# A change to a kernel

A Trainium2 kernel in Tile. Each change is traced through the code before it is run; then its result is given, and at the end why.

## The inputs

From the reference program:

~~~python
D_MODEL = 1024
BATCH = 1
SEQ = 1024
DEPTH = 1
DEC_BATCH = 8
DEC_SEQ = 8
PAST_LEN = 8192
PAGE_SIZE = 128
D_MIX = D_MODEL
A_HEADS = 4
A_WIDTH = D_MIX // 4
A_HEAD_DIM = A_WIDTH // A_HEADS
CHUNK = 128
B_WIDTH = D_MIX // 4
CONV_B = 3
C_WIDTH = D_MIX // 2
SSM_HEAD_DIM = 64
SSM_HEADS = C_WIDTH // SSM_HEAD_DIM
SSM_GROUPS = 2
SSM_HPG = SSM_HEADS // SSM_GROUPS
D_STATE = 128
CONV_C = 4
SSD_CHUNK = 128
SSM_CONV_DIM = C_WIDTH + 2 * SSM_GROUPS * D_STATE
D_FF = 4 * D_MODEL
EPS = 1e-5
D_IN = 2 * A_WIDTH + 3 * B_WIDTH + C_WIDTH + SSM_CONV_DIM + SSM_HEADS
kernel_name = "hybrid_chunkmlp_shortconv_ssd_decoder_step"
_drawn_inputs = setup_inputs
def setup_inputs(seed: int = 0) -> dict:
    key = jax.random.key(seed)
    ks = jax.random.split(key, 24)
    nrm = lambda k, shape, s: jax.random.normal(k, shape, jnp.float32) * s
    dt0 = jnp.exp(jax.random.uniform(ks[10], (DEPTH, SSM_HEADS), jnp.float32)
                  * (np.log(0.1) - np.log(0.001)) + np.log(0.001))
    return {
        "x_prompt": nrm(ks[0], (BATCH, SEQ, D_MODEL), 1.0),
        "x_sample": nrm(ks[1], (DEC_BATCH, DEC_SEQ, D_MODEL), 1.0),
        "state_conv": nrm(ks[2], (DEPTH, DEC_BATCH, CONV_B - 1, B_WIDTH), 0.5),
        "state_ssm_conv": nrm(ks[3], (DEPTH, DEC_BATCH, CONV_C - 1, SSM_CONV_DIM), 1.0),
        "state_ssm": nrm(ks[4], (DEPTH, DEC_BATCH, SSM_HEADS, SSM_HEAD_DIM, D_STATE), 0.1),
        "norm1": 1.0 + nrm(ks[5], (DEPTH, D_MODEL), 0.02),
        "w_in": nrm(ks[6], (DEPTH, D_MODEL, D_IN), D_MODEL ** -0.5),
        "w_s": nrm(ks[7], (DEPTH, A_HEADS, CHUNK, CHUNK), CHUNK ** -0.5),
        "b_s": nrm(ks[8], (DEPTH, A_HEADS, CHUNK), 0.1),
        "conv_w": nrm(ks[9], (DEPTH, CONV_B, B_WIDTH), CONV_B ** -0.5),
        "ssm_conv_w": nrm(ks[11], (DEPTH, CONV_C, SSM_CONV_DIM), CONV_C ** -0.5),
        "ssm_conv_b": nrm(ks[12], (DEPTH, SSM_CONV_DIM), 0.02),
        "dt_bias": dt0 + jnp.log(-jnp.expm1(-dt0)),
        "a_log": jnp.log(jax.random.uniform(ks[13], (DEPTH, SSM_HEADS), jnp.float32, 1.0, 16.0)),
        "d_skip": 1.0 + nrm(ks[14], (DEPTH, SSM_HEADS), 0.02),
        "ssm_norm": 1.0 + nrm(ks[15], (DEPTH, C_WIDTH), 0.02),
        "w_out": nrm(ks[16], (DEPTH, D_MIX, D_MODEL), D_MIX ** -0.5),
        "norm2": 1.0 + nrm(ks[17], (DEPTH, D_MODEL), 0.02),
        "w_ff1": nrm(ks[18], (DEPTH, D_MODEL, D_FF), D_MODEL ** -0.5),
        "w_ff2": nrm(ks[19], (DEPTH, D_FF, D_MODEL), D_FF ** -0.5),
        "final_norm": 1.0 + nrm(ks[20], (D_MODEL,), 0.02),
    }
def setup_inputs(seed=0):
    import zlib
    import numpy as np
    out = dict(_drawn_inputs(seed))
    spreads = {}
    factors = {'d_skip': 5.107, 'ssm_norm': 4.669, 'norm2': 3.635, 'final_norm': 8.776, 'b_s': 5.525}
    for name, (base, spread) in spreads.items():
        noise = np.random.default_rng([zlib.crc32(name.encode()), seed]).standard_normal(out[name].shape)
        drawn = base * np.exp(spread * noise) if base else spread * noise
        out[name] = __import__('jax').numpy.asarray(drawn.astype(out[name].dtype))
    for name, factor in factors.items():
        out[name] = (out[name] * factor).astype(out[name].dtype)
    return out
~~~

## The kernel

This version passes the check below. Parts that the changes do not touch are left out, as marked.

~~~python
import itertools
from contextlib import ExitStack
import concourse.bass as bass
import concourse.tile as tile
from concourse import mybir
F32 = mybir.dt.float32
F32R = mybir.dt.float32r
BF16 = mybir.dt.bfloat16
AF = mybir.ActivationFunctionType
ALU = mybir.AluOpType
PSUM = bass.MemoryType.PSUM
DRAM = bass.MemoryType.DRAM
P = 128
D = 1024
KT = D // P
SEQ = 1024
NB = 8
NJ = 8
TS = NB * NJ
T = SEQ + TS
L = 128
NC = SEQ // L
# ... lines 23 to 26 left out
CH = ((0, 364), (364, 364), (728, 360))
# ... lines 28 to 41 left out
def _layout():
    o = 0
    for name, n in (("g1", 8), ("wdt", 64), ("eps", 1), ("ones", 128), ("dtb", 8), ("alog", 8), ("sconvw", 32),
                    ("sconvb", 8), ("ident", 128), ("tri", 128), ("btri", 64), ("btrid", 64),
                    ("bones", 64), ("bmask", 8), ("mask4", 4), ("cmask", 120), ("eye64", 64), ("eye2", 8), ("sst", 192),
# ... lines 47 to 61 left out
def body(nc, tc, I, O):
    ctx = ExitStack()
    V, S, G, PE, SY = nc.vector, nc.scalar, nc.gpsimd, nc.tensor, nc.sync
# ... lines 65 to 72 left out
    big = bigp.tile([P, KT * 2 * T], F32R, name="big")
    def C(name):
        o, n = PCOLS[name]
        return cp[:, o:o + n]
# ... lines 77 to 80 left out
    def split_w(st, cuts=(0, 1024), pool=None):
        w = (pool or whlp).tile([P, 2, 1024], F32R, name="whl")
        for a, b in zip(cuts, cuts[1:]):
            S.copy(out=w[:, 0, a:b], in_=st[:, a:b])
            V.tensor_tensor(out=w[:, 1, a:b], in0=st[:, a:b], in1=w[:, 0, a:b].bitcast(F32),
                            op=ALU.subtract)
        return w
    w_plan = [I["w_in"][f] for f in W_IN_ORDER] + [I["w_out"][f] for f in range(KT)] * 2
    w_st, w_sp = {}, {}
    w_pos = [0]
    def w_load(i):
        if i < len(w_plan) and i not in w_st:
            w_st[i] = load_w(w_plan[i])
    def w_split(i):
        if i < len(w_plan) and i not in w_sp:
            w_sp[i] = split_w(w_st[i], HC if i == 0 else (0, 1024))
    def next_w():
        i = w_pos[0]
        w_pos[0] += 1
        w_load(i)
        w_split(i)
        w_load(i + 1)
        w_split(i + 1)
        w_load(i + 2)
        return w_sp[i]
    def mm3(ps, w, k, xt, c0, n, start, stop):
        hi, lo = w[:, 0, k * P:(k + 1) * P], w[:, 1, k * P:(k + 1) * P]
        xh, xl = xt[:, 0, c0:c0 + n], xt[:, 1, c0:c0 + n]
        PE.matmul(ps[:, :n], hi, xh, start=start, stop=False)
        PE.matmul(ps[:, :n], lo, xh, start=False, stop=False)
        PE.matmul(ps[:, :n], hi, xl, start=False, stop=stop)
    def gemm_units(w, xts, ks, evac, hooks=(), first=None):
        for c, (c0, n) in enumerate(CH):
            ps = first if first is not None and c == 0 else gp.tile([P, 512], F32, name="gps", tag="g")
            for i, k in enumerate(ks):
                mm3(ps, w, k, xts[k], c0, n, i == 0, i == len(ks) - 1)
            if c < len(hooks):
                hooks[c]()
            evac(c, ps)
            yield
    def gemm(w, xts, ks, evac, hooks=(), first=None):
        for _ in gemm_units(w, xts, ks, evac, hooks, first):
            pass
    def gemm_k_outer(w, xts, ks, evac):
        pss = [gp.tile([P, 512], F32, name="gps", tag="g") for _ in CH]
        for i, k in enumerate(ks):
            for ps, (c0, n) in zip(pss, CH):
                mm3(ps, w, k, xts[k], c0, n, i == 0, i == len(ks) - 1)
        for c, ps in enumerate(pss):
            evac(c, ps)
    def rms_scale(psums, tp, ttag, ss, dst, nfeat, parts=True):
        if parts:
            hi = tp.tile([P, T], F32R, name="rhi", tag=ttag)
            lo = tp.tile([P, T], F32R, name="rlo", tag=ttag)
            S.copy(out=hi, in_=ss)
            V.tensor_tensor(out=lo, in0=ss, in1=hi.bitcast(F32), op=ALU.subtract)
            for ps, (c0, n) in zip(psums, CH):
                PE.matmul(ps[:, :n], ones, hi[:, c0:c0 + n], start=True, stop=False)
                PE.matmul(ps[:, :n], ones, lo[:, c0:c0 + n], start=False, stop=True)
        v = tp.tile([P, T], F32, name="rv", tag=ttag)
        t = tp.tile([P, T], F32, name="rt", tag=ttag)
        for ps, (c0, n) in zip(psums, CH):
            if not parts:
                PE.matmul(ps[:, :n], C("ones"), ss[:, c0:c0 + n], start=True, stop=True)
            S.activation(out=t[:, c0:c0 + n], in_=ps[:, :n], func=AF.Ln, bias=C("eps"),
                         scale=1.0 / nfeat)
            V.tensor_scalar(out=v[:, c0:c0 + n], in0=ps[:, :n], scalar1=1.0 / nfeat, scalar2=EPS,
                            op0=ALU.mult, op1=ALU.add)
        S.activation(out=dst, in_=t, func=AF.Exp, scale=-0.5)
        for c0, n in CH:
            cs = slice(c0, c0 + n)
            V.tensor_tensor(out=t[:, cs], in0=dst[:, cs], in1=dst[:, cs], op=ALU.mult)
            V.scalar_tensor_tensor(out=t[:, cs], in0=t[:, cs], scalar=-0.5, in1=v[:, cs],
                                   op0=ALU.mult, op1=ALU.mult)
            V.scalar_tensor_tensor(out=dst[:, cs], in0=t[:, cs], scalar=1.5, in1=dst[:, cs],
                                   op0=ALU.add, op1=ALU.mult)
    p1 = ExitStack()
    tmpp = p1.enter_context(tc.tile_pool(name="tmpp", bufs=2))
    cbp = p1.enter_context(tc.tile_pool(name="cbp", bufs=2))
    catp = p1.enter_context(tc.tile_pool(name="catp", bufs=2))
    sml = p1.enter_context(tc.tile_pool(name="sml", bufs=1))
    pps = ExitStack()
    gp = pps.enter_context(tc.tile_pool(name="gp", bufs=3, space=PSUM))
    ap = pps.enter_context(tc.tile_pool(name="ap", bufs=5, space=PSUM))
    ones = const.tile([P, P], F32R, name="onesr")
    def aslots():
# ... lines 167 to 177 stand in the diff
    for i in range(N_WARM):
        PE.matmul(wps, warm[:, :P], warm, start=i == 0, stop=i == N_WARM - 1)
    xg = []
    xts = []
    for k in range(KT):
        xt = midp.tile([P, 1112], F32, name="xt", tag="mid")
        xts.append(xt)
        if k == 0:
            SY.dma_start(out=xt[:, :364], in_=I["xT"][k][:, :364])
            S.dma_start(out=cp[:, :PC_A], in_=I["cpack"][:, :PC_A])
            st0 = w_st[0] = wstp.tile([P, 1024], F32, name="wst")
            S.dma_start(out=st0[:, :HC[1]], in_=w_plan[0][:, :HC[1]])
            SY.dma_start(out=xt[:, 364:T], in_=I["xT"][k][:, 364:])
        else:
            SY.dma_start(out=xt[:, :T], in_=I["xT"][k])
        if k == 1:
            SY.dma_start(out=st0[:, HC[1]:], in_=w_plan[0][:, HC[1]:])
    w_load(1)
    SY.dma_start(out=cp[:, PC_A:PC_B], in_=I["cpack"][:, PC_A:PC_B])
    SY.dma_start(out=cp[:, PC_B:], in_=I["cpack"][:, PC_B:PC_W])
    def square(k):
        xt = xts[k][:, :T]
        S.activation(out=ss if k == 0 else xt, in_=xt, func=AF.Square)
# ... lines 201 to 206 stand in the diff
        g = C("g1")[:, k:k + 1]
        for a, e in (((0, 364), (364, T)) if k == 0 else ((0, T),)):
            if k > 2:
                S.activation(out=b[:, 0, a:e], in_=xt[:, a:e], func=AF.Identity, scale=g)
            else:
                V.tensor_scalar(out=b[:, 0, a:e], in0=xt[:, a:e], scalar1=g, scalar2=None, op0=ALU.mult)
        if k == 0:
# ... lines 214 to 223 stand in the diff
            add_square(k - 2)
        xg.append(b)
    w_split(1)
    square(KT - 1)
    add_square(KT - 2)
    add_square(KT - 1)
    def evac_mul(c, ps, dst, rhs=None):
        rhs = rstd if rhs is None else rhs
        c0, n = CH[c]
        V.tensor_tensor(out=dst[:, c0:c0 + n], in0=ps[:, :n], in1=rhs[:, c0:c0 + n], op=ALU.mult)
    def pad_parts(buf, pad, src, c):
        c0, n = CH[c]
        if c < 2:
            return [(buf[:, pad + c0:pad + c0 + n], src[:, :n], lambda a: a[:, c0:c0 + n])]
        m, w = SEQ - c0, NJ + pad
        sb = buf[:, pad + SEQ:pad + SEQ + NB * w].rearrange("p (b w) -> p b w", w=w)
        rows = lambda a: a.rearrange("p (b w) -> p b w", w=NJ)
        return [(buf[:, pad + c0:pad + SEQ], src[:, :m], lambda a: a[:, c0:SEQ]),
                (sb[:, :, pad:], rows(src[:, m:n]), lambda a: rows(a[:, SEQ:T]))]
    def evac_pad(c, ps, buf, pad, rhs=None):
        rhs = rstd if rhs is None else rhs
        for o, i, tok in pad_parts(buf, pad, ps, c):
            V.tensor_tensor(out=o, in0=i, in1=tok(rhs), op=ALU.mult)
    S.copy(out=ones, in_=C("ones"))
    stC = sml.tile([P, 8, 27], F32, name="stC")
    xcS = sml.tile([P, 8, TS], F32, name="xcS")
    mids = {}
    def conv_c(i, buf):
        sb = buf[:, 3 + SEQ:].rearrange("p (b w) -> p b w", w=11)
        G.tensor_copy(out=stC[:, i, 0:3], in_=buf[:, SEQ:SEQ + 3])
        G.tensor_copy(out=stC[:, i, 3:27].rearrange("p (b w) -> p b w", w=3), in_=sb[:, :, 8:11])
        o = midp.tile([P, 1112], F32, name="xc", tag="mid")
        w = C("sconvw")[:, i * 4:i * 4 + 4]
        S.activation(out=o, in_=buf[:, 0:1112], func=AF.Identity, scale=w[:, 0:1],
                     bias=C("sconvb")[:, i:i + 1])
        for k in range(1, 4):
            V.scalar_tensor_tensor(out=o, in0=buf[:, k:k + 1112], scalar=w[:, k:k + 1], in1=o,
                                   op0=ALU.mult, op1=ALU.add)
        S.activation(out=o, in_=o, func=AF.Silu)
        G.tensor_copy(out=xcS[:, i].rearrange("p (b w) -> p b w", w=NJ),
                      in_=o[:, 1024:1112].rearrange("p (b w) -> p b w", w=11)[:, :, 3:11])
        mids[i] = o
    def new_buf(pad, prev):
        w = NJ + pad
        buf = cbp.tile([P, 1115], F32, name="cb", tag="cb")
        G.memset(buf[:, 0:pad], 0.0)
        G.tensor_copy(out=buf[:, pad + SEQ:pad + SEQ + NB * w].rearrange("p (b w) -> p b w", w=w)[:, :, 0:pad],
                      in_=prev.rearrange("p (b w) -> p b w", w=pad))
        return buf
    def proj_c(i, hooks=()):
        buf = new_buf(3, C("sst")[:, i * 24:(i + 1) * 24])
# ... lines 275 to 283 stand in the diff
                          start=k == 0 and h == 0, stop=k == KT - 1 and h == 1)
            if h == 0:
# ... lines 286 to 301 stand in the diff
    for c in range(3):
# ... lines 303 to 309 stand in the diff
    e2 = sml.tile([P, 9, 8], F32, name="e2")
    s2 = sml.tile([P, 9, 8], F32, name="s2")
    dt = sml.tile([P, 9, 8], F32, name="dt")
    av = sml.tile([P, 9, 8], F32, name="av")
    na = sml.tile([P, 8], F32, name="na")
    dpv = []
    def dt_tokens(cs):
        if not dpv:
            dps = ap.tile([P, 512], F32, name="aps", tag="a")
# ... lines 319 to 327 stand in the diff
        bias8 = C("dtb").unsqueeze(1).broadcast_to([P, NC, 8])
        V.tensor_tensor(out=xb[:, 0:NC], in0=dpv[0][:, 0:NC], in1=bias8, op=ALU.add)
        V.tensor_tensor(out=xb[:TS, NC], in0=dpv[0][:TS, NC], in1=C("dtb")[:TS], op=ALU.add)
        S.activation(out=ee, in_=xb, func=AF.Abs)
        S.activation(out=ee, in_=ee, func=AF.Exp, scale=-1.0)
        V.tensor_scalar(out=e2, in0=ee, scalar1=2.0, scalar2=None, op0=ALU.add)
        V.reciprocal(out=e2, in_=e2)
        V.tensor_tensor(out=ee, in0=ee, in1=e2, op=ALU.mult)
        V.tensor_tensor(out=s2, in0=ee, in1=ee, op=ALU.mult)
        V.tensor_scalar(out=e2, in0=s2, scalar1=2.0 / 17, scalar2=2.0 / 15, op0=ALU.mult, op1=ALU.add)
        for q in (13, 11, 9, 7, 5, 3, 1):
            V.tensor_tensor(out=e2, in0=e2, in1=s2, op=ALU.mult)
            V.tensor_scalar(out=e2, in0=e2, scalar1=2.0 / q, scalar2=None, op0=ALU.add)
        V.tensor_tensor(out=e2, in0=e2, in1=ee, op=ALU.mult)
        V.scalar_tensor_tensor(out=dt, in0=xb, scalar=0.0, in1=e2, op0=ALU.max, op1=ALU.add)
        S.activation(out=na, in_=C("alog"), func=AF.Exp)
        V.tensor_scalar(out=na, in0=na, scalar1=-1.0, scalar2=None, op0=ALU.mult)
        V.tensor_tensor(out=av, in0=dt, in1=na.unsqueeze(1).broadcast_to([P, 9, 8]), op=ALU.mult)
    asm = sml.tile([TS, NB, 8], F32, name="asm")
    cum = sml.tile([P, 64], F32, name="cum")
    cumS = sml.tile([P, 8], F32, name="cumS")
    cumT = sml.tile([64, L], F32, name="cumT")
    cumTS = sml.tile([8, TS], F32, name="cumTS")
    scr = dram.tile([64, L], F32, name="scr")
    scrS = dram.tile([8, TS], F32, name="scrS")
    ecum = sml.tile([P, 64], F32, name="ecum")
    ecumS = sml.tile([P, 8], F32, name="ecumS")
    cd = sml.tile([P, 64], F32, name="cd")
    cdS = sml.tile([P, NB, 8], F32, name="cdS")
    dend = sml.tile([P, 64], F32, name="dend")
    dendS = sml.tile([TS, 8], F32, name="dendS")
    def cumsums():
        aP = av[:, 0:NC].rearrange("p c h -> p (c h)")
        aS = av[:TS, NC]
        V.tensor_tensor(out=asm, in0=aS.unsqueeze(1).broadcast_to([TS, NB, 8]),
                        in1=C("bmask")[:TS].unsqueeze(2).broadcast_to([TS, NB, 8]), op=ALU.mult)
        cps = ap.tile([P, 512], F32, name="aps", tag="a")
        PE.matmul(cps[:, 0:64], C("tri"), aP, start=True, stop=True)
        PE.matmul(cps[:, 64:128], C("ones"), aP, start=True, stop=True)
        PE.matmul(cps[:, 128:192], C("ones")[:TS], asm.rearrange("p b h -> p (b h)"), start=True, stop=True)
        o = PCOLS["btri"][0]
        PE.matmul(cps[:, 192:200], cp[:TS, o:o + 2 * TS], aS, start=True, stop=True)
        PE.matmul(cps[:TS, 200:208], C("bones")[:TS], aS, start=True, stop=True)
        PE.matmul(cps[:64, 256:384], aP, C("tri"), start=True, stop=True)
        PE.matmul(cps[:8, 384:448], aS, C("btri")[:TS], start=True, stop=True)
        V.tensor_copy(out=cumT, in_=cps[:64, 256:384])
        V.tensor_copy(out=cumTS, in_=cps[:8, 384:448])
        V.tensor_copy(out=cum, in_=cps[:, 0:64])
        V.tensor_copy(out=cumS, in_=cps[:, 192:200])
        SY.dma_start(out=scr, in_=cumT)
        SY.dma_start(out=scrS, in_=cumTS)
        V.tensor_tensor(out=dend, in0=cps[:, 64:128], in1=cum, op=ALU.subtract)
        V.tensor_tensor(out=dendS, in0=cps[:TS, 200:208], in1=cumS[:TS], op=ALU.subtract)
        S.activation(out=dend, in_=dend, func=AF.Exp)
        S.activation(out=dendS, in_=dendS, func=AF.Exp)
        S.activation(out=ecum, in_=cum, func=AF.Exp)
        S.activation(out=ecumS, in_=cumS, func=AF.Exp)
        S.activation(out=cd, in_=cps[:, 64:128], func=AF.Exp)
        S.activation(out=cdS, in_=cps[:, 128:192].rearrange("p (b h) -> p b h", h=8), func=AF.Exp)
    for i, hooks in ((6, [lambda: dt_tokens((0, 1, 2)), lambda: dt_tokens((3, 4, 5)), softplus]), (7, ()), (0, ()), (1, [cumsums]), (2, ()), (3, ())):
        proj_c(i, hooks)
    S.dma_start(out=O["stC"], in_=stC)
    stB = sml.tile([P, 2, 18], F32, name="stB")
    catB = []
    V.tensor_tensor(out=ss, in0=rstd, in1=rstd, op=ALU.mult)
    def proj_b(i):
        cg = tmpp.tile([P, T], F32, name="cg", tag="t")
        yield from gemm_units(next_w(), xg, range(KT),
                              lambda c, ps: evac_mul(c, ps, cg, ss))
        buf = new_buf(2, C("cst")[:, i * 16:(i + 1) * 16])
        yield from gemm_units(next_w(), xg, range(KT),
                              lambda c, ps: evac_pad(c, ps, buf, 2, cg))
        sb = buf[:, 2 + SEQ:2 + SEQ + 80].rearrange("p (b w) -> p b w", w=10)
        G.tensor_copy(out=stB[:, i, 0:2], in_=buf[:, SEQ:SEQ + 2])
        G.tensor_copy(out=stB[:, i, 2:18].rearrange("p (b w) -> p b w", w=2), in_=sb[:, :, 8:10])
        y = catp.tile([P, T], F32, name="yb", tag="yb")
        yield from gemm_units(next_w(), xg, range(KT),
                              lambda c, ps: evac_mul(c, ps, y))
        cv = cbp.tile([P, 1115], F32, name="cv", tag="cb")
        w = C("convw")[:, i * 3:i * 3 + 3]
        W = 1104
        S.activation(out=cv[:, :W], in_=buf[:, 0:W], func=AF.Identity, scale=w[:, 0:1])
# ... lines 410 to 412 left out
        V.tensor_tensor(out=y[:, :SEQ], in0=y[:, :SEQ], in1=cv[:, :SEQ], op=ALU.mult)
        V.tensor_tensor(out=y[:, SEQ:].rearrange("p (b w) -> p b w", w=NJ),
                        in0=y[:, SEQ:].rearrange("p (b w) -> p b w", w=NJ),
                        in1=cv[:, SEQ:SEQ + 80].rearrange("p (b w) -> p b w", w=10)[:, :, 2:10],
# ... lines 417 to 421 left out
    ident = C("ident")
    def hp(a):
        return a.rearrange("p (h e) -> p h e", e=HD)
    def bc(a, n):
        return a.unsqueeze(2).broadcast_to([a.shape[0], a.shape[1], n])
    def ssd_front(n, xsrc, bsrc, csrc, dtc, dendc, cumc, dec, mask):
        xps = ap.tile([P, 512], F32, name="aps", tag="a")
        for i in range(4):
            PE.transpose(xps[:n, i * P:(i + 1) * P], xsrc(i), ident)
        bps = ap.tile([P, 512], F32, name="aps", tag="a")
        for g in range(2):
            PE.transpose(bps[:n, g * P:(g + 1) * P], bsrc(g), ident)
            PE.matmul(bps[:n, 256 + g * n:256 + (g + 1) * n], bsrc(g), csrc(g), start=True, stop=True)
        xdt = ssd.tile([P, 512], F32, name="xdt", tag="xdt")
        V.tensor_tensor(out=hp(xdt)[:n], in0=hp(xps)[:n], in1=bc(dtc, HD), op=ALU.mult)
        xw = ssd.tile([P, 512], F32, name="xw", tag="xw")
        V.tensor_tensor(out=hp(xw)[:n], in0=hp(xdt)[:n], in1=bc(dendc, HD), op=ALU.mult)
        bt = ssd.tile([P, 256], F32, name="bt", tag="bt")
        S.copy(out=bt[:n], in_=bps[:n, 0:256])
        cbm = ssd.tile([P, 2 * L], F32, name="cbm", tag="cbm")
        V.tensor_tensor(out=cbm[:n, :2 * n].rearrange("p (g t) -> p g t", t=n),
                        in0=bps[:n, 256:256 + 2 * n].rearrange("p (g t) -> p g t", t=n),
                        in1=mask.unsqueeze(1).broadcast_to([n, 2, n]), op=ALU.mult)
        for h in range(H):
            S.activation(out=dec[:, h], in_=dec[:, h], func=AF.Relu, scale=-1.0, bias=cumc[:, h:h + 1])
        S.activation(out=dec, in_=dec, func=AF.Exp, scale=-1.0)
        for g in range(2):
            V.tensor_tensor(out=dec[:, 4 * g:4 * g + 4], in0=dec[:, 4 * g:4 * g + 4],
                            in1=cbm[:n, g * n:(g + 1) * n].unsqueeze(1).broadcast_to([n, 4, n]),
                            op=ALU.mult)
        return xw, bt, dec, xdt
    def ssd_y(n, dec, xdt):
        yps = ap.tile([P, 512], F32, name="aps", tag="a")
# ... lines 455 to 458 left out
    def ssd_back(n, yt, xsrc, dst):
        tps = ap.tile([P, 512], F32, name="aps", tag="a")
        for i in range(4):
            if n == P:
                PE.transpose(tps[:, i * n:(i + 1) * n], yt[:, i * P:(i + 1) * P], ident)
# ... lines 464 to 468 left out
    def stages_chunk(c):
        tk = slice(c * L, (c + 1) * L)
        hs = slice(c * 8, (c + 1) * 8)
        st = {}
        def front():
            dec = ssd.tile([P, 8, L], F32, name="dec", tag="dec")
            SY.dma_start(out=dec.rearrange("p h t -> p (h t)"),
                         in_=scr[hs].rearrange("h t -> (h t)").partition_broadcast(P))
            st["f"] = ssd_front(L, lambda i: mids[i][:, tk], lambda g: mids[4 + g][:, tk],
                                lambda g: mids[6 + g][:, tk], dt[:, c], dend[:, hs], cum[:, hs],
                                dec, C("tri"))
        def middle():
            xw, bt, dec, xdt = st["f"]
            yps = ssd_y(L, dec, xdt)
            yt = ssd.tile([P, 512], F32, name="yt", tag="yt")
            if c == 0:
                S.copy(out=yt, in_=yps)
            else:
                ops = ap.tile([P, 512], F32, name="aps", tag="a")
# ... lines 488 to 492 left out
            sps = ap.tile([P, 512], F32, name="aps", tag="a")
# ... lines 494 to 496 left out
            if c == 0:
                S.copy(out=hT, in_=sps)
# ... lines 499 to 501 left out
            if c == NC - 1:
                S.dma_start(out=O["ssm_p"], in_=hT)
            st["y"] = yt
        def back():
            ssd_back(L, st["y"], lambda i: mids[i][:, tk], lambda i: mids[i][:, tk])
        return front, middle, back
    def stages_sample():
        st = {}
        def front():
            dec = ssd.tile([P, 8, L], F32, name="dec", tag="dec")[:TS, :, :TS]
            SY.dma_start(out=dec, in_=scrS.rearrange("h t -> (h t)").partition_broadcast(TS).rearrange(
                "p (h t) -> p h t", t=TS))
            xw, bt, _, xdt = ssd_front(TS, lambda i: xcS[:, i], lambda g: xcS[:, 4 + g],
                                       lambda g: xcS[:, 6 + g], dt[:TS, NC], dendS, cumS[:TS], dec,
# ... lines 516 to 518 left out
            S.copy(out=yt, in_=yps[:TS])
            bx = ssd.tile([P, 2, 768], F32R, name="bx", bufs=1)
            for src, n, tag, div, o in ((bt, 256, "xw", 1, 0), (xw, 512, "hh", 2, 256)):
                hl = ssd.tile([P, 2, n], F32R, name="hl", tag=tag, bufs=2 if tag == "xw" else 1)[:TS]
                S.copy(out=hl[:, 0], in_=src[:TS])
                V.tensor_tensor(out=hl[:, 1], in0=src[:TS], in1=hl[:, 0].bitcast(F32), op=ALU.subtract)
# ... lines 525 to 530 left out
            S.copy(out=ch[:, :, 0], in_=c32)
            V.tensor_tensor(out=ch[:, :, 1], in0=c32, in1=ch[:, :, 0].bitcast(F32), op=ALU.subtract)
            st.update(bx=bx, ch=ch, yt=yt)
        def batch(b):
            def run():
                if b == 0:
                    st["o"] = ap.tile([P, 512], F32, name="aps", tag="a")
# ... lines 538 to 541 left out
                S.copy(out=hh[:, 0], in_=h0)
                G.tensor_tensor(out=hh[:, 1], in0=h0, in1=hh[:, 0].bitcast(F32), op=ALU.subtract)
                cm = ssd.tile([P, 2, 2 * TS], F32R, name="cm", tag="cm")
                m = C("cmask")[:, TS - NJ * (b + 1):2 * TS - NJ * (b + 1)]
                G.tensor_tensor(out=cm.rearrange("p g (h t) -> p (g h) t", t=TS),
                                in0=st["ch"].rearrange("p g h t -> p (g h) t").bitcast(F32),
                                in1=m.unsqueeze(1).broadcast_to([P, 4, TS]), op=ALU.mult)
                for g in range(2):
                    e = slice(g * 256, (g + 1) * 256)
                    PE.matmul(ops[:, e], cm[:, g], hh[:, 0, e], start=b == 0 and g == 0, stop=False,
                              skip_group_check=True)
                    PE.matmul(ops[:TS, e], cm[:, g, :TS], hh[:, 1, e], start=False,
                              stop=b == NB - 1 and g == 1, skip_group_check=True)
# ... lines 555 to 558 left out
                sps = ap.tile([P, 512], F32, name="aps", tag="a")
# ... lines 560 to 566 left out
        def back():
# ... lines 568 to 570 left out
            ssd_back(TS, yo, lambda i: xcS[:, i], lambda i: mids[i][:, SEQ:T])
        return [front] + [batch(b) for b in range(NB)] + [back]
    cs = [stages_chunk(c) for c in range(NC)]
    sm = stages_sample()
    order = [sm[0], cs[0][0], cs[1][0]]
    for c in range(NC):
# ... lines 577 to 580 left out
        if c + 2 < NC:
            order.append(cs[c + 2][0])
    order += [cs[NC - 1][2], sm[-1]]
    zs = []
    def proj_z(i):
        z = tmpp.tile([P, T], F32, name="z", tag="t")
        yield from gemm_units(next_w(), xg, range(KT),
                              lambda c, ps: evac_mul(c, ps, z))
        S.activation(out=z, in_=z, func=AF.Silu)
        zs.append(z)
    def gate(i):
        y = mids[i][:, :T]
        V.tensor_tensor(out=y, in0=y, in1=zs[i], op=ALU.mult)
        if i == 0:
            S.activation(out=ss, in_=y, func=AF.Square)
        else:
            sq = tmpp.tile([P, T], F32, name="sq", tag="t")
# ... lines 598 to 603 left out
    for u, _ in enumerate(chain(proj_b(0), proj_b(1), proj_z(0), proj_z(1))):
# ... lines 605 to 610 left out
    S.dma_start(out=O["stB"], in_=stB)
# ... lines 612 to 614 left out
    for i in (2, 3):
        for _ in proj_z(i):
# ... lines 617 to 621 left out
    def norm_c():
        rms_scale(aslots(), tmpp, "t", ss, rstc, 512)
# ... lines 624 to 629 left out
    wm = am.tile([P, 4, L], F32, name="wm")
    V.tensor_tensor(out=wm, in0=cw[:, :4 * L].rearrange("p (h t) -> p h t", t=L),
                    in1=C("tri").unsqueeze(1).broadcast_to([P, 4, L]), op=ALU.mult)
    wms = am.tile([TS, 4, TS], F32, name="wms")
    V.tensor_tensor(out=wms, in0=cw[:TS, 4 * L:].rearrange("p (h t) -> p h t", t=TS),
                    in1=C("btri")[:TS].unsqueeze(1).broadcast_to([TS, 4, TS]), op=ALU.mult)
    vt = am.tile([P, NC, 256], F32, name="vt")
    vts = am.tile([TS, 256], F32, name="vts")
    sT = am.tile([P, NC, 256], F32, name="sT")
    sTs = am.tile([TS, 256], F32, name="sTs")
    vs = []
    def proj_v(i, hooks):
        v = midp.tile([P, 1112], F32, name="v", tag="mid")
        gemm(next_w(), xg, range(KT), lambda c, ps: evac_mul(c, ps, v), hooks)
        S.activation(out=v[:, :T], in_=v[:, :T], func=AF.Gelu)
        vs.append(v)
    def turn(i):
        v = vs[i]
        for q in range(2):
            tps = ap.tile([P, 512], F32, name="aps", tag="a")
            for c in range(4):
                PE.transpose(tps[:, c * P:(c + 1) * P], v[:, (4 * q + c) * L:(4 * q + c + 1) * L], ident)
            S.copy(out=vt[:, 4 * q:4 * q + 4, i * P:(i + 1) * P],
                   in_=tps.rearrange("p (c e) -> p c e", e=P))
        tps = ap.tile([P, 512], F32, name="aps", tag="a")
        PE.transpose(tps[:TS, :P], v[:, SEQ:T], ident)
        S.copy(out=vts[:, i * P:(i + 1) * P], in_=tps[:TS, :P])
    def mix(i):
        for hh in range(2):
            h = 2 * i + hh
            es = slice(h * HD, (h + 1) * HD)
            mps = ap.tile([P, 512], F32, name="aps", tag="a")
# ... lines 662 to 665 left out
            mps = ap.tile([P, 512], F32, name="aps", tag="a")
# ... lines 667 to 671 left out
    def half(t, k):
        o = (t * KT + k) * 2 * NH
        return big[:, o:o + 2 * NH].rearrange("p (h n) -> p h n", h=2)
    def split_cat(j, src):
        for t in range(2):
            b, s = half(t, j), src[:, t * NH:(t + 1) * NH]
            S.copy(out=b[:, 0], in_=s)
            V.tensor_tensor(out=b[:, 1], in0=s, in1=b[:, 0].bitcast(F32), op=ALU.subtract)
    us = []
    for i in range(2):
        u = midp.tile([P, 1112], F32, name="u", tag="mid")
        evac = lambda c, ps: evac_mul(c, ps, u)
        if i == 0:
            gemm(next_w(), xg, range(KT), evac, [lambda: None, lambda: turn(1), lambda: mix(1)])
            S.dma_start(out=O["v_p"], in_=vt[:, NC - 1])
            S.dma_start(out=O["v_s"], in_=vts)
        else:
            gemm_k_outer(next_w(), xg, range(KT), evac)
# ... lines 690 to 692 left out
        S.activation(out=u[:, :T], in_=u[:, :T], func=AF.Gelu)
        for q in range(2):
            tps = ap.tile([P, 512], F32, name="aps", tag="a")
            for c in range(4):
                PE.transpose(tps[:, c * P:(c + 1) * P], sT[:, 4 * q + c, i * P:(i + 1) * P], ident)
            us_ = u[:, 512 * q:512 * q + 512]
            V.tensor_tensor(out=us_, in0=us_, in1=tps, op=ALU.mult)
        tps = ap.tile([P, 512], F32, name="aps", tag="a")
        PE.transpose(tps[:, :TS], sTs[:, i * P:(i + 1) * P], ident[:TS, :TS])
        V.tensor_tensor(out=u[:, SEQ:T], in0=u[:, SEQ:T], in1=tps[:, :TS], op=ALU.mult)
# ... lines 703 to 715 left out
    S.activation(out=rstd[:, 0:1], in_=C("ones")[:, 0:1], func=AF.Sqrt)
# ... lines 717 to 724 left out
    def proj_out(t, f):
        w = next_w()
        if t == 0 and f + 2 < KT:
            load_x1(f + 2)
        pss = [gp.tile([P, 512], F32, name="gps", tag="g") for _ in range(2)]
        xr = x1[f][:, t * NH:(t + 1) * NH]
        units = [(c, k) for c in range(2) for k in korder]
        if t == 0 and f in (0, KT - 1):
# ... lines 733 to 745 left out
    def token_sums(ps, parts, n):
        for h, a in enumerate(parts):
            for j in range(n):
                token_sum(ps, a, j, h == 0 and j == 0, h == len(parts) - 1 and j == n - 1)
    def token_sum(ps, a, j, start, stop):
        PE.matmul(ps[:NW, j * NR:(j + 1) * NR], a[:, j * NW:(j + 1) * NW], C("ones")[:, 0:NR], start=start, stop=stop,
                  skip_group_check=True)
# ... lines 753 to 755 left out
        ps = ps[:NW, :n * NR].rearrange("p (n k) -> p n k", k=NR)[:, :, 0]
        S.activation(out=r, in_=ps, func=AF.Sqrt, bias=C("eps")[:NW], scale=1.0 / D)
        S.activation(out=v, in_=ps, func=AF.Identity, bias=C("eps")[:NW], scale=1.0 / D)
        V.reciprocal(out=r, in_=r)
        V.scalar_tensor_tensor(out=t, in0=r, scalar=-0.5, in1=v, op0=ALU.mult, op1=ALU.mult)
        V.tensor_tensor(out=u, in0=r, in1=t, op=ALU.mult)
        V.scalar_tensor_tensor(out=r, in0=u, scalar=1.5, in1=r, op0=ALU.add, op1=ALU.mult)
        return r
    def rsqrt_tokens(ps, parts, n):
        token_sums(ps, parts, n)
        return token_rsqrt(ps, n)
    def spread(bps, r):
        for j in range(r.shape[1]):
            PE.matmul(bps[:, j * NW:(j + 1) * NW], r[:, j:j + 1].broadcast_to([NW, P]), C("ident")[:NW, :NW],
# ... lines 770 to 772 left out
    CQ = (slice(0, NQ), slice(NQ, NH))
    xq = {}
    def norm_quarter(b, t, r):
        xq[b, t] = [qtile("xq").rearrange("p (k n) -> p k n", k=2) for _ in range(2)]
        cs = slice(t * NH, (t + 1) * NH)
# ... lines 778 to 781 left out
    def split(hi, lo, src, sign=1.0):
        if sign == 1.0:
            S.copy(out=hi, in_=src)
            V.tensor_tensor(out=lo, in0=src, in1=hi.bitcast(F32), op=ALU.subtract)
        else:
            S.activation(out=hi, in_=src, func=AF.Identity, scale=sign)
            V.scalar_tensor_tensor(out=lo, in0=src, scalar=sign, in1=hi.bitcast(F32),
                                   op0=ALU.mult, op1=ALU.subtract)
# ... lines 790 to 795 left out
    def form(j, x11, x12, x21, x22, op):
        if j == 6:
            op(ALU.subtract, x12, x22, x12)
            op(ALU.add, x11, x11, x12)
        elif j == 5:
            op(ALU.subtract, x11, x11, x22)
            return x11
        elif j == 4:
            op(ALU.subtract, x12, x11, x21)
# ... lines 805 to 807 left out
        V.tensor_tensor(out=out, in0=a, in1=b, op=o)
# ... lines 809 to 846 left out
        V.tensor_tensor(out=s1, in0=a21, in1=a22, op=ALU.add)
        V.tensor_tensor(out=a21, in0=a21, in1=a11, op=ALU.add)
        V.tensor_tensor(out=raw[hb, "s2"], in0=a11, in1=s1, op=ALU.add)
# ... lines 850 to 854 left out
    def prep(n):
# ... lines 856 to 868 left out
        if n in (LAST2 + 3, LAST2 + 4):
            whl[n] = [qtile("wl", F32R)[:, :1024] for _ in range(2)]
# ... lines 871 to 882 left out
    def mm_tile(o, w, xv, ks, m, cs, start):
        for k in range(ks):
            hi, lo = (w[h][:, (m * ks + k) * P:(m * ks + k + 1) * P] for h in range(2))
            xh, xl = (xv[k][:, h, cs] for h in range(2))
            PE.matmul(o, hi, xh, start=start and k == 0, stop=False, skip_group_check=True)
            PE.matmul(o, lo, xh, start=False, stop=False, skip_group_check=True)
            PE.matmul(o, hi, xl, start=False, stop=k == ks - 1, skip_group_check=True)
    for q in ("11", "21", "22", "12"):
        load_q(0, q)
    for f in range(KT):
        proj_out(0, f)
    for f in range(KT):
# ... lines 895 to 898 left out
        if f == 0:
            r0 = rsqrt_tokens(ap.tile([P, 512], F32, name="aps", tag="a"), [ss[:, :NH]], 2 * NT)
        elif f == 1:
            for c in range(2):
                ps = ap.tile([P, 512], F32, name="aps", tag="a")
                spread(ps, r0[:, c * NT:(c + 1) * NT])
                S.copy(out=rstd[:, CQ[c]], in_=ps[:, :NQ])
            norm_quarter(0, 0, two(rstd[:, :NH]))
        elif f == 2:
            norm_quarter(1, 0, two(rstd[:, :NH]))
# ... lines 909 to 917 left out
    def bank(pool=None):
        return (pool or next(turns)).tile([P, 2, 512], F32, name="ps", tag="ps")
# ... lines 920 to 924 left out
    def early_products():
        ps = [bank() for _ in range(2)]
        p1, f11 = (early.setdefault(k, qtile("f" + k).rearrange("p (m n) -> p m n", m=2)) for k in ("p1", "11"))
        for x in range(2):
            v = xview(x)
            for m in range(2):
                for c in range(2):
                    mm_tile(ps[m][:, c, :NQ], whl[14 + x], [v[:, k] for k in range(4)], 4, m, CQ[c], x == 0)
                if x == 0:
                    S.copy(out=two(p1[:, m]), in_=ps[m][:, :, :NQ])
# ... lines 935 to 939 left out
    def ff1(i):
# ... lines 941 to 947 left out
        def copy_out(name, ps):
            t = f[name] = pair("f" + name)
            for m in range(2):
                if i == 1:
                    V.tensor_tensor(out=two(t[:, m]), in0=two(early["p1"][:, m]), in1=ps[m][:, :, :NQ], op=ALU.add)
                else:
                    S.copy(out=two(t[:, m]), in_=ps[m][:, :, :NQ])
# ... lines 955 to 965 left out
        for pos, j in enumerate(ords):
# ... lines 967 to 971 left out
            if j == 1 or (i == 1 and j == 6):
                ps = ca = [bank() for _ in range(2)]
# ... lines 974 to 977 left out
            else:
                ps = pb = [bank() for _ in range(2)]
            for m in range(2):
                for c in range(2):
# ... lines 982 to 985 left out
                    if i == 0 and pos == 0 and (m, c) == (1, 0):
                        for h in range(2):
                            spread(rb[:, h], r1[:, h * NT:(h + 1) * NT])
                        S.copy(out=two(rstd[:, NH:]), in_=rb[:, :, :NQ])
            if i == 0 and pos == 0:
                norm_quarter(1, 1, two(rstd[:, NH:]))
# ... lines 992 to 994 left out
            elif j == 2:
                add_in("11", ps)
                relu2("11", 1.0)
                if not i:
                    norm_quarter(0, 1, two(rstd[:, NH:]))
# ... lines 1000 to 1040 left out
            if i == NFB - 1:
                if pos == 4:
                    f["op22"] = fviews(x % 3 * XS)
                    split_f(f["op22"], f["22"], slice(0, NH), 1.0)
# ... lines 1045 to 1049 left out
                if pos < 3:
                    into, op = (((0, 1), ALU.add), ((1, 1), ALU.subtract), ((1, 0), ALU.subtract))[pos]
# ... lines 1052 to 1056 left out
    def row(a, t, m, cs=slice(0, NH)):
# ... lines 1058 to 1060 left out
    def fslot(n):
# ... lines 1062 to 1064 left out
        return [qtile("fo", F32R).rearrange("p (h n) -> p h n", h=2) for _ in range(2)]
# ... lines 1066 to 1068 left out
    def ff2_operand(f, j, dst):
        src = form(j, f["11"], f["12"], f.get("21"), f["22"], op)
        split_f(dst, src, slice(0, NH), -1.0 if j == 6 else 1.0)
# ... lines 1072 to 1081 left out
    INTO = {1: (0, 0, ALU.add), 7: (1, 1, ALU.subtract), 4: (1, 0, ALU.subtract), 2: (0, 0, ALU.add),
            5: (1, 1, ALU.subtract), 3: (0, 1, ALU.add), 6: (0, 1, ALU.add)}
    def ff2(i, f):
        fo = f["fo"]
        for pos in PAIRS2:
# ... lines 1087 to 1089 left out
            for u, (h, m) in enumerate([e for e in units if e[0] < len(pos)]):
# ... lines 1091 to 1097 left out
                if j == 6:
                    if i == 0:
                        if m % 2 == 0:
                            acc.append(qtile("acc").rearrange("p (m n) -> p m n", m=2))
                        S.copy(out=two(u2(m)), in_=ps[:, :, :NQ])
# ... lines 1103 to 1108 left out
                if len(pos) == 1:
                    if u == 0:
                        op(ALU.subtract, f["12"], f["22"], f["12"])
# ... lines 1112 to 1114 left out
                    elif u == 2:
                        f["fo"][2] = fslot(7 * i + 2)
                        split_f(f["fo"][2], f["11"], slice(0, NH), -1.0)
# ... lines 1118 to 1127 left out
    def ff2_last(f):
# ... lines 1129 to 1144 left out
        for u, (pos, m) in enumerate(units):
# ... lines 1146 to 1149 left out
            put(LAST_ORDER2[pos], m, pss[m][:, :, :NQ], slice(0, NH))
# ... lines 1151 to 1155 left out
    def last_products(fo, put):
# ... lines 1157 to 1159 left out
        for m in range(4):
            for c in range(2):
                mm_tile(p2[m][:, c, :NQ], whl[LAST2 + 4], fo[4], 2, m, CQ[c], True)
            put(2, m, p2[m][:, :, :NQ], slice(0, NH))
# ... lines 1164 to 1171 left out
        ca = [one() for _ in range(4)]
        sums_ps = bank(ppb)
        spa = bank(ppb)
        def tile(c, j, m):
            ps = ca[m][:, :NQ]
            mm_tile(ps, whl[LAST2 + LAST_ORDER2.index(j)], fo[LAST_ORDER2.index(j)], 2, m, CQ[c], j == 5)
            put(j, m, ps, CQ[c])
            square(2 + c, (m + 4 if j == 5 else m,))
# ... lines 1180 to 1194 left out
        S.copy(out=two(rstd[:, HALF[0]]), in_=spa[:, :, :NQ])
        scs[0] = rstd[:, HALF[0]], spa[:, :, :NQ]
# ... lines 1197 to 1226 left out
    sqs, sums, rs, scs, yos = {}, {}, {}, {}, {}
    HALF = {0: slice(0, NH), 2: slice(NH, NH + NQ), 3: slice(NH + NQ, T)}
# ... lines 1229 to 1232 left out
        per = T // n
# ... lines 1234 to 1238 left out
        per = T // width(ci)
        return sqs[ci, f // per][:, f % per]
    def add_up(ci, fs):
        s = sums[ci] = ss[:, HALF[ci]]
        for f in fs:
            if f == 5:
                G.tensor_tensor(out=s, in0=sq_of(ci, 4), in1=sq_of(ci, 5), op=ALU.add)
            elif f not in (3, 4):
                G.tensor_tensor(out=s, in0=s, in1=sq_of(ci, f), op=ALU.add)
    def add_in(ci, f, g):
        V.tensor_tensor(out=sq_of(ci, f), in0=sq_of(ci, f), in1=sq_of(ci, g), op=ALU.add)
    def rms_mm(ci, ps):
        token_sums(ps, [sums[ci]] + [sq_of(ci, f) for f in ((2, 3) if ci == 3 else (3,))], NT)
    def spread_to(ci, ps):
        spread(ps, rs[ci])
        S.copy(out=rstd[:, HALF[ci]], in_=ps[:, :NQ])
        scs[ci] = rstd[:, HALF[ci]], ps[:, :NQ]
    def yo_of(ci, f):
        per = T // width(ci)
# ... lines 1258 to 1263 left out
    def scale(ci, fs):
        cs = HALF[ci]
        per = T // width(ci)
        sc, bps = scs[ci]
        for f in fs:
            yo = yo_of(ci, f)
            if f in (1, 5, 7):
                G.tensor_tensor(out=yo, in0=yo, in1=sc, op=ALU.mult)
# ... lines 1272 to 1291 left out
_OUTS = {
    "yT": (KT, P, T), "v_p": (P, 256), "v_s": (TS, 256), "stB": (P, 2, 18), "stC": (P, 8, 27),
    "ssm_p": (P, 512), "ssm_s": (NB, P, 512),
}
def _pack(np, v):
# ... lines 1297 to 1303 left out
    rep = lambda a: np.broadcast_to(a, (P, a.shape[-1]))
    put("g1", feat(v["norm1"][0]))
    put("wdt", v["w_in"][0][:, 2816:2824].reshape(KT, P, 8).transpose(1, 0, 2))
# ... lines 1307 to 1312 left out
    put("ident", np.eye(P, dtype=f))
# ... lines 1314 to 1323 left out
    put("eye2", np.concatenate([np.eye(8, dtype=f), np.eye(8, dtype=f), np.zeros((16, 8), f)]), 32)
# ... lines 1325 to 1335 left out
    for b in range(NB):
        r = slice(b * NJ, (b + 1) * NJ)
# ... lines 1338 to 1340 left out
def kernel(**inputs):
# ... lines 1342 to 1352 left out
    ins = {
        "xT": np.ascontiguousarray(x.T).reshape(KT, P, T),
# ... lines 1355 to 1362 left out
    I = {k: nc.dram_tensor(k, a.shape, F32, kind="ExternalInput").ap() for k, a in ins.items()}
# ... lines 1364 to 1371 left out
    return (
        c(y[:SEQ]).reshape(1, SEQ, D),
        c(y[SEQ:]).reshape(NB, NJ, D),
# ... lines 1375 to 1383 left out
~~~

## The check

Each version is built for the chip and then run in the instruction-level simulator with its race detector on. The run must end, and the outputs must be finite and agree with the reference within bounds. A version can fail by a data race, a semaphore race, a deadlock, NaN or inf, wrong values, a read of memory that it has not written, or a refusal by the build. The simulator fills memory that was never written with NaN and refuses most reads of bytes that still belong to an earlier tile. Tile gives a tile its slot at its first write; tiles of one tag take their slots in the order in which the code first writes them, while other ready work may be reordered; a deadlock over slots is found when the kernel is built.

## Change 1, to the kernel above

~~~diff
--- before.py
+++ after.py
@@ -167,11 +167,8 @@
         return [ap.tile([P, 512], F32, name="aps", tag="a") for _ in CH]
     ss = statp.tile([P, T], F32, name="ss")
     rstd = statp.tile([P, T], F32, name="rstd")
-    wdt = sml.tile([P, KT, 32], F32R, name="wdt")
-    wd = C("wdt").rearrange("p (k m) -> p k m", m=8)
-    zz = sml.tile([P, KT, 16], F32, name="zz")
-    G.memset(zz, 0.0)
-    V.tensor_copy(out=wdt[:, :, 16:32], in_=zz)
+    wdt = sml.tile([P, KT, 32], F32, name="wdt")
+    G.memset(wdt, 0.0)
     warm = tmpp.tile([P, 512], BF16, name="warm", tag="t")
     G.memset(warm, 0.0)
     wps = ap.tile([P, 512], F32, name="aps", tag="a")
@@ -201,6 +198,15 @@
     def add_square(k):
         if k > 0:
             V.tensor_tensor(out=ss, in0=ss, in1=xts[k][:, :T], op=ALU.add)
+    V.tensor_tensor(out=wdt[:, :, 0:8], in0=C("wdt").rearrange("p (k m) -> p k m", m=8),
+                    in1=C("g1").unsqueeze(2).broadcast_to([P, KT, 8]), op=ALU.mult)
+    psd = ap.tile([P, 512], F32, name="aps", tag="a")
+    DTQ = SEQ // 4
+    def dt_products(k):
+        parts = [(j, 0, DTQ, j * DTQ) for j in range(4)] + [(j, DTQ, 32, SEQ + 32 * j) for j in range(2)]
+        for j, o, n, t in parts:
+            PE.matmul(psd[32 * j:32 * j + 32, o:o + n], wdt[:, k], xts[k][:, t:t + n],
+                      start=k == 0 and o == 0, stop=k == KT - 1, skip_group_check=True)
     for k in range(KT):
         xt = xts[k]
         b = big[:, k * 2 * T:(k + 1) * 2 * T].rearrange("p (h t) -> p h t", h=2)
@@ -214,10 +220,6 @@
             w_split(0)
         V.scalar_tensor_tensor(out=b[:, 1], in0=xt[:, :T], scalar=g, in1=b[:, 0].bitcast(F32),
                                op0=ALU.mult, op1=ALU.subtract)
-        if k == 0:
-            V.tensor_copy(out=wdt[:, :, 0:8], in_=wd)
-            V.tensor_tensor(out=wdt[:, :, 8:16], in0=wd, in1=wdt[:, :, 0:8].bitcast(F32),
-                            op=ALU.subtract)
         if k:
             square(k - 1)
         if k > 2:
@@ -275,9 +277,9 @@
         gemm(next_w(), xg, range(KT), lambda c, ps: evac_pad(c, ps, buf, 3), hooks)
         conv_c(i, buf)
     ps0 = [gp.tile([P, 512], F32, name="gps", tag="g") for _ in CH]
-    psd = [ap.tile([P, 512], F32, name="aps", tag="a") for _ in CH]
     w0 = next_w()
     for k in range(KT):
+        dt_products(k)
         for h in range(2):
             for ps, (c0, n) in zip(ps0, CH):
                 PE.matmul(ps[:, :n], w0[:, 0, k * P:(k + 1) * P], xg[k][:, h, c0:c0 + n],
@@ -286,16 +288,13 @@
                 for ps, (c0, n) in zip(ps0, CH):
                     PE.matmul(ps[:, :n], w0[:, 1, k * P:(k + 1) * P], xg[k][:, 0, c0:c0 + n],
                               start=False, stop=False)
-            for ps, (c0, n) in zip(psd, CH):
-                PE.matmul(ps[:32, :n], wdt[:, k], xg[k][:, h, c0:c0 + n],
-                          start=k == 0 and h == 0, stop=k == KT - 1 and h == 1)
     buf = new_buf(3, C("sst")[:, 4 * 24:5 * 24])
     for c in range(3):
         for o, i, tok in pad_parts(buf, 3, ps0[c], c):
             S.copy(out=o, in_=i)
-    dtT = tmpp.tile([P, T], F32, name="dtT", tag="t")[:32]
-    for ps, (c0, n) in zip(psd, CH):
-        S.copy(out=dtT[:, c0:c0 + n], in_=ps[:32, :n])
+    dtT = tmpp.tile([P, T], F32, name="dtT", tag="t")[:, :DTQ + 32]
+    S.copy(out=dtT[:, :DTQ], in_=psd[:, :DTQ])
+    S.copy(out=dtT[:64, DTQ:], in_=psd[:64, DTQ:DTQ + 32])
     buf5 = new_buf(3, C("sst")[:, 5 * 24:6 * 24])
     gemm(next_w(), xg, range(KT), lambda c, ps: evac_pad(c, ps, buf5, 3),
          first=ap.tile([P, 512], F32, name="aps", tag="a"), hooks=[lambda: rms_scale(aslots(), catp, "yb", ss, rstd, D, False)])
@@ -303,7 +302,12 @@
         for o, i, tok in pad_parts(buf, 3, ps0[c], c):
             V.tensor_tensor(out=o, in0=o, in1=tok(rstd), op=ALU.mult)
     conv_c(4, buf)
-    V.tensor_tensor(out=dtT, in0=dtT, in1=rstd[:32], op=ALU.mult)
+    for j in range(4):
+        r = slice(32 * j, 32 * j + 32)
+        V.tensor_tensor(out=dtT[r, :DTQ], in0=dtT[r, :DTQ], in1=rstd[r, j * DTQ:(j + 1) * DTQ], op=ALU.mult)
+        if j < 2:
+            V.tensor_tensor(out=dtT[r, DTQ:], in0=dtT[r, DTQ:], in1=rstd[r, SEQ + 32 * j:SEQ + 32 * j + 32],
+                            op=ALU.mult)
     conv_c(5, buf5)
     xb = sml.tile([P, 9, 8], F32, name="xb")
     ee = sml.tile([P, 9, 8], F32, name="ee")
@@ -319,9 +323,14 @@
             dpv.append(dps[:, :72].rearrange("p (c h) -> p c h", h=8))
         for c in cs:
             if c < NC:
-                PE.matmul(dpv[0][:, c], dtT[:, c * L:(c + 1) * L], C("eye2")[:32], start=True, stop=True)
+                r = slice(32 * (c // 2), 32 * (c // 2) + 32)
+                PE.matmul(dpv[0][:, c], dtT[r, c % 2 * L:(c % 2 + 1) * L], C("ident")[r, r.start:r.start + 8],
+                          start=True, stop=True)
             else:
-                PE.matmul(dpv[0][:TS, NC], dtT[:, SEQ:T], C("eye2")[:32], start=True, stop=True)
+                for j in range(2):
+                    r = slice(32 * j, 32 * j + 32)
+                    PE.matmul(dpv[0][r, NC], dtT[r, DTQ:], C("ident")[r, r.start:r.start + 8],
+                              start=True, stop=True)
     def softplus():
         dt_tokens((6, 7, 8))
         G.memset(xb, 0.0)
~~~

### Trace

1. The hunks, in order.
- Hunk 1: `wdt` becomes an F32 tile [P, 8, 32], zeroed by GpSimd. `zz`, the view `wd` and the copy into columns 16:32 go.
- Hunk 2: VectorE writes `wdt[:, :, 0:8]` as the dt weights times `g1`. One `psd` from `ap`, tag "a", replaces three. `DTQ` is 256. `dt_products(k)` is defined over `psd` quadrants and `xts[k]`.
- Hunk 3: the hi/lo split of `wdt` at k == 0 goes.
- Hunk 4: the three-tile `psd` goes, and `dt_products(k)` is called at the top of each trip of the `ps0` loop.
- Hunk 5: the old dt matmuls on `xg` go. `dtT` becomes [P, 288] and is filled by two ScalarE copies.
- Hunk 6: the multiply by `rstd` is done per 32-partition quadrant.
- Hunk 7: `dt_tokens` takes its rows from quadrant c // 2, with blocks of `ident` in place of `eye2`.

2. Hunk 1 and the weights. Are all 32 columns of `wdt` written? `G.memset(wdt, 0.0)` covers 8*32 columns, then VectorE writes 0:8 of each k. The overlap is a write after a write that Tile orders. `C("wdt")` and `C("g1")` come from `cp`, whose DMAs are issued before this point in the text: `cp[:, :PC_A]`, then PC_A:PC_B, then the rest. Tile makes VectorE wait for the DMA that writes those columns. `wd` has no other printed reader. Closed. Both matmul operands are now F32, so no F32R operand mixes with them.

3. Algebra intended. The old operand was `xg[k]`, that is x*g1 as hi and lo, times wdt hi and lo. The new one is (wdt*g1) times raw x. These are equal if `xts[k]` still holds raw x at the read. Columns 8:32 give zero rows.

4. The bank of `psd`. For k = 0 the parts are (0,0,256,0), (1,0,256,256), (2,0,256,512), (3,0,256,768), (0,256,32,1024), (1,256,32,1056). Ends: 768+256 = 1024 and 1056+32 = 1088 = T. Does a start in quadrant 1 clear quadrant 0? The Trainium skill's PSUM page gives the zero region as the bank times the quadrants written, so each start clears only its own quadrant. The pieces at column 256 have start False. They follow their quadrant's start, find clear bits and overwrite, then accumulate for k = 1..7. All use K = 128, so they are column tiles and not row tiles. Closed; 288 fp32 fit in 512.

5. Slots of tag "a", 5 of them: `wps` is first, then `psd`, then `first`, then three from `aslots()`. With `wps` done, that is 1+1+3 = 5 live at most, and `psd` is released by the two copies to `dtT`, which stand before `first` is written. No cycle is visible.

6. Contents of `xts[k]` when `dt_products(k)` runs. Who writes those bytes last? First the DMA of `I["xT"][k]`. Then `square(k)`: `S.activation(out=ss if k == 0 else xt, in_=xt, func=AF.Square)`, where `xt = xts[k][:, :T]`. For k = 0 the output is `ss`, so `xts[0]` stays raw. For k = 1..7 the square lands in `xts[k]` itself.

7. Order of those calls. In the preparation loop, trip 1 calls `square(0)`, trip 2 `square(1)`, trip 5 `square(4)` and trip 7 `square(6)`. After the loop come `square(KT - 1)` and the last `add_square` calls. Only later does the text reach `ps0`, `w0 = next_w()` and `for k in range(KT): dt_products(k)`. Could the scheduler let the matmul read earlier? Tile records the matmul as a read after the square's write, so it must wait for the square. At k = 0 the moving operand is x. At k = 1, 4 and 7 it is x squared. Does anything restore x? `add_square(k)` only reads `xts[k]`, and the printed code has no second load into it. The omitted lines of the kernel before this loop are shown in the diff and hold none.

8. Size of the error. For 7 of 8 feature blocks dt gets w*g1*x^2 in place of w*g1*x. With x of unit variance and w of about 1/32, the wrong sum has a standard deviation near sqrt(3) and is unrelated to the correct one of about 1. After `rstd`, bias and softplus, `dt` stays finite but is wrong by order one. It feeds `av`, the cumulative sums, the decays and `xdt`, so `ssm_p`, `ssm_s` and yT all move. The state `ssm_p` scales directly with dt and no norm hides it.

9. `dtT`. The copy of `psd[:, :256]` reads four written quadrants, and the copy of `[:64, 256:288]` reads quadrants 0 and 1. Columns 256:288 of partitions 64:128 are unwritten; does anyone read them? The multiply is guarded by `if j < 2` and the last matmuls use j in 0, 1. Closed. `rstd[r, ...]` has the same value on all partitions, because the sum uses a [P,128] block of ones.

10. `dt_tokens`. For c = 0, rows are 0:32 and columns 0:128; for c = 5, rows 64:96 and columns 128:256; for c = 7, rows 96:128. `ident[r, r.start:r.start+8]` has row i matched to column i for i < 8, so the selection is right. For c = 8, dtT[r, 256:288] is 32 tokens, written to output partitions r. Indices are right.

11. Row tiles. The call with (0, 1, 2) has c = 0, 1 on row tile 0 and c = 2 on row tile 32, all written to the one bank of `dps`. The Trainium skill's PSUM page says two TensorE writes from different row tiles of one tiling mode into one bank and quadrant can collide; here only queue order separates them. c = 0 and c = 2 cover the same quadrants, so this is a real hazard on the chip. Whether the simulator reports it is not settled by the printed code. It depends on overlap, while step 7 does not.

12. Weighing. The squared operand of steps 6 to 8 is certain on every schedule, finite, and present in the outputs. The row-tile conflict of step 11 is possible and would be reported earlier if detected. No NaN arises: softplus takes the absolute value before Exp, and dt is finite. The forecast is wrong values, with the bank conflict as the main alternative.

Verdict before the run: it gives wrong values (chance of passing: 2 in 100).

### Result

The version failed with a data race.

~~~text
PsumBankConflict: PSUM bank conflict (core 0): PE WRITE(aps_508) and the earlier PE WRITE(aps_508) both use PSUM bank 7, partitions 0-31, and nothing orders them: the earlier instruction is PE instruction #237 and engine PE is only synchronized with PE instructions through #211. PSUM collision: two Tensor Engine matmuls from different row tiles (stationary operands at SBUF partitions 0 and 32, tiling mode 32x128) write the same PSUM bank quadrant (partitions 0-127 and 0-127) without ordering. The PE array runs different row tiles of one tiling mode concurrently; on trn2 this is NRT error 1004 (PSUM_COLLISION) at 4 or more fp32 columns per matmul and silently wrong sums at 1-2 columns.
Prior Instruction I-510 :  PE Matmult out=[dt.float32@aps_508_set+8:[[512, 128], [1, 8]]] in=[dt.float32@cp_75_set+257:[[1171, 32], [1, 8]], dt.float32@dtT_313_set+128:[[1088, 32], [1, 128]]] start_tensor_calc=True stop_tensor_calc=True tile_size=(32, 128) tile_position=(0, 0) 
Current Instruction I-511 :  PE Matmult wait:S[DVE_49]>=48 out=[dt.float32@aps_508_set+16:[[512, 128], [1, 8]]] in=[dt.float32@cp_75_set+37761:[[1171, 32], [1, 8]], dt.float32@dtT_313_set+34816:[[1088, 32], [1, 128]]] start_tensor_calc=True stop_tensor_calc=True tile_size=(32, 128) tile_position=(32, 0) 
~~~

## Trying a fix

Step 11 found the reported conflict: `aps_508` is `dps`, where I-510 is c = 1 at tile position (0, 0) and I-511 is c = 2 at (32, 0), unordered in bank 7. Steps 6 to 8 hold a second fault, the squared `xts[k]`. The repair must supply one row tile for `dps`, including c = 8, and dt products placed ahead of each square.

~~~diff
--- before.py
+++ after.py
@@ -210,4 +210,5 @@
     for k in range(KT):
         xt = xts[k]
+        dt_products(k)
         b = big[:, k * 2 * T:(k + 1) * 2 * T].rearrange("p (h t) -> p h t", h=2)
         g = C("g1")[:, k:k + 1]
@@ -280,5 +281,4 @@
     w0 = next_w()
     for k in range(KT):
-        dt_products(k)
         for h in range(2):
             for ps, (c0, n) in zip(ps0, CH):
@@ -324,11 +324,11 @@
         for c in cs:
             if c < NC:
-                r = slice(32 * (c // 2), 32 * (c // 2) + 32)
-                PE.matmul(dpv[0][:, c], dtT[r, c % 2 * L:(c % 2 + 1) * L], C("ident")[r, r.start:r.start + 8],
+                q = 32 * (c // 2)
+                PE.matmul(dpv[0][:, c], dtT[:, c % 2 * L:(c % 2 + 1) * L], C("ident")[:, q:q + 8],
                           start=True, stop=True)
             else:
                 for j in range(2):
                     r = slice(32 * j, 32 * j + 32)
-                    PE.matmul(dpv[0][r, NC], dtT[r, DTQ:], C("ident")[r, r.start:r.start + 8],
+                    PE.matmul(dpv[0][r, NC], dtT[:TS, DTQ:], C("ident")[:TS, r.start:r.start + 8],
                               start=True, stop=True)
     def softplus():
~~~

Columns of `ident` select the same row through K = 128, and through K = 64 for the samples, so all row tiles start at 0. All contracted rows are written. `dt_products(k)` now precedes `square(k)` in the text, so the square waits for the raw reads. The slot order stays `wps`, `psd`. Remaining risks are the 64-row column tile at partition 32, not run before, and an unseen fault downstream; both seem small. Chance of passing: 84 in 100.

The patched version passed the check.

The run confirms that the two repairs together pass, with outputs in bounds; neither was tested alone, nor was the patched version run on a chip. It cures both faults. The dt weights, the single `psd` and the quadrants of `dtT` stay, and no wait on PE is added by hand. It gives up the 32-row contractions in `dt_tokens`. The sentence that the repair must supply one row tile for `dps` was too strict: a separate PSUM tile for each row tile would also keep them off one bank, though that was not run.

## Why change 1 failed

The Trainium skill's PSUM page decides the case: different row tiles may not access one bank at once, and software must order them; disjoint columns do not help. Before the change `dtT` had 32 rows from partition 0, so all of `dt_tokens` used row tile 0.

The second fault has its own rule: a read placed in the text after an overwrite gets the new bytes, and Tile keeps that order.

A chip would be exposed too. The outputs have 8 fp32 columns, and the page measured error 1004 from 4 columns up when such writes overlap. Whether this pair overlaps in time was not run.

The trace in hindsight. Step 11 reached the mechanism, but wrote that whether the simulator reports it "is not settled by the printed code" and that it "depends on overlap". It assumed that a collision must be seen in time. The check has a race detector, and a race needs only the absence of ordering. I-511 does carry a wait, but on VectorE; by the message its engine is synchronized with PE instructions only through #211, and the earlier matmul is #237.

Step 11's phrase "only queue order separates them" should have decided the case, since queue order is no wait between row tiles.

Step 12 then ranked the certain wrong values first, although outputs are compared only if the run ends.

Steps 6 to 8 follow from the printed code. Step 7 was wrong that the omitted lines before the loop are all shown in the diff: lines 65 to 72 and 77 to 80, for example, are not. They stand before `xts` is made, so its conclusion is not touched. The effect of the squares on the failing version was not run. The patched version lacks this fault, because it calls `dt_products(k)` in trip k and `square(k)` follows later.

To carry over. When a change slices a matmul's contraction rows at 0, 32, 64 and 96, list the PSUM bank and quadrants that each row tile writes.
